# A change to a kernel

A Trainium2 kernel in Tile for eight cores. Each change is traced through the code before it is run; then its result is given, and at the end why.

## The inputs

From the reference program:

~~~python
D_MODEL = 2048
BATCH = 1
SEQ = 512
DEPTH = 1
CHUNK = 64
N_META = 16
FRONT_PAD = CHUNK - N_META
Q_BLOCK = 128
EPS = 1e-6
RET_WIDTH = D_MODEL // 2
RET_DV = 128
RET_HEADS = RET_WIDTH // RET_DV
RET_DK = 128
RET_QK = RET_HEADS * RET_DK
DIFF_WIDTH = D_MODEL // 2
DIFF_DH = 64
DIFF_DV = 2 * DIFF_DH
DIFF_HEADS = DIFF_WIDTH // DIFF_DV
DIFF_QK = DIFF_HEADS * 2 * DIFF_DH
MIX_WIDTH = RET_WIDTH + DIFF_WIDTH
IN_SIZES = [RET_QK, RET_QK, RET_WIDTH, RET_WIDTH, DIFF_QK, DIFF_QK, DIFF_WIDTH, DIFF_WIDTH]
IN_WIDTH = sum(IN_SIZES)
kernel_name = 'hymba_retention_diffattn_chunk_causal'
_drawn_inputs = setup_float32
def setup_float32(seed: int = 0) -> dict:
    key = jax.random.key(0)
    ks = jax.random.split(key, 13)
    f32 = jnp.float32
    return {
        'x': jax.random.normal(ks[0], (BATCH, SEQ, D_MODEL), f32),
        'meta_tokens': jax.random.normal(ks[1], (N_META, D_MODEL), f32),
        'norm_g': 1.0 + 0.01 * jax.random.normal(ks[2], (DEPTH, D_MODEL), f32),
        'w_in': jax.random.normal(ks[3], (DEPTH, D_MODEL, IN_WIDTH), f32) * D_MODEL ** -0.5,
        'w_out': jax.random.normal(ks[4], (DEPTH, MIX_WIDTH, D_MODEL), f32) * MIX_WIDTH ** -0.5,
        'ret_norm_g': 1.0 + 0.01 * jax.random.normal(ks[5], (DEPTH, RET_WIDTH), f32),
        'diff_norm_g': 1.0 + 0.01 * jax.random.normal(ks[6], (DEPTH, DIFF_WIDTH), f32),
        'lambda_q1': 0.1 * jax.random.normal(ks[7], (DEPTH, DIFF_DH), f32),
        'lambda_k1': 0.1 * jax.random.normal(ks[8], (DEPTH, DIFF_DH), f32),
        'lambda_q2': 0.1 * jax.random.normal(ks[9], (DEPTH, DIFF_DH), f32),
        'lambda_k2': 0.1 * jax.random.normal(ks[10], (DEPTH, DIFF_DH), f32),
        'final_norm_g': 1.0 + 0.01 * jax.random.normal(ks[11], (D_MODEL,), f32),
    }
def setup_float32(seed=0):
    import zlib
    import numpy as np
    out = dict(_drawn_inputs(seed))
    spreads = {}
    factors = {'norm_g': 5.747,
     'ret_norm_g': 55.812,
     'diff_norm_g': 64.0,
     'lambda_q1': 26.864,
     'lambda_k1': 41.952,
     'lambda_q2': 28.925,
     'lambda_k2': 43.862,
     'final_norm_g': 33.7}
    for name, (base, spread) in spreads.items():
        noise = np.random.default_rng([zlib.crc32(name.encode()), seed]).standard_normal(out[name].shape)
        drawn = base * np.exp(spread * noise) if base else spread * noise
        out[name] = __import__('jax').numpy.asarray(drawn.astype(out[name].dtype))
    for name, factor in factors.items():
        out[name] = (out[name] * factor).astype(out[name].dtype)
    return out
def setup_inputs():
    return {k: jnp.asarray(v).astype(jnp.bfloat16) for k, v in setup_float32(0).items()}
~~~

## The kernel

This version passes the check below.

~~~python
import numpy as np
import ml_dtypes
import concourse.bass as bass
from concourse import mybir
from concourse.libnrt import PhysicalAddress, logical_to_physical_core_id
from concourse.replica_groups import get_dma_mask_from_physical
BF = mybir.dt.bfloat16
U16 = mybir.dt.uint16
F32 = mybir.dt.float32
ACT = mybir.ActivationFunctionType
ALU = mybir.AluOpType
AX = mybir.AxisListType
D = 2048
KT = 16
NM = 16
PIECES = ((0, 2), (2, 4), (4, 8), (8, 12), (12, 14), (14, 16))
EPS = 1e-6
LAM_INIT = 0.8 - 0.6 * float(np.exp(-0.3 * 0))
NEG = -1e30
OCLIP = 2.0**66
OVER = 2.0**108
FSC = 2.0**-22
LMAX = 88.7
LAMCLIP = 2.0**115
def input_shard_spec():
    return {
        "x": (None, ("core_a", "core_b", "hbm"), None),
        "w_out": (None, None, ("core_a", "core_b", "hbm")),
        "ret_norm_g": (None, ("core_a", "core_b", "hbm")),
        "diff_norm_g": (None, ("core_a", "core_b", "hbm")),
        "final_norm_g": (("core_a", "core_b", "hbm"),),
    }
def _tables():
    bf = ml_dtypes.bfloat16
    p = np.arange(128)
    tab = np.zeros((8, 128, 1152), np.float32)
    lin = np.zeros((8, 2, 528), np.float32)
    pos = 48 + np.arange(528)
    for h in range(8):
        s8 = 2.0 ** (2 - h)
        t, s = p[:, None], p[None, :]
        c = np.where(s > t, -2.0 * s8 * (s - t), 0.0)
        c = np.where((t < 64) & (s >= 64), NEG, c)
        tab[h, :, :128] = c
        lg = np.log(np.float32(1.0 - 2.0 ** (-5.0 - h)))
        s, tt = p[:, None], np.arange(512)[None, :]
        dec = np.exp(lg * np.abs(tt - s)) * 128.0**-0.5
        dec = np.where((s >= 64) & (tt < 64), 0.0, dec)
        tab[h, :, 128:640] = dec
        tab[h, :NM, 640:] = np.exp(lg * ((64 + np.arange(512))[None, :] - (48 + np.arange(NM))[:, None])) * 128.0**-0.5
        lin[h, 0] = s8 * 64 * (pos // 64)
        lin[h, 1] = s8 * (pos % 64)
    return tab.astype(bf), lin.astype(bf)
def kernel(tc, ins, outs):
    nc = tc.nc
    out = outs[0]
    x, w_in, w_out = ins["x"], ins["w_in"], ins["w_out"]
    tab_np, lin_np = _tables()
    tab_d = nc.inline_tensor(tab_np, name="tab_const")
    lin_d = nc.inline_tensor(lin_np, name="lin_const")
    def after(inst, other, why):
        tc.add_manual_dep(inst.ins, other.ins.name, mybir.DependencyInfo(mybir.DependencyClass.Sync, mybir.DependencyReason.DATA), reason=why)
    with (
        tc.sbuf_pool(name="const", bufs=1) as cp,
        tc.sbuf_pool(name="work", bufs=3) as wk,
        tc.psum_pool(name="ptr", bufs=2) as ptr,
        tc.psum_pool(name="ppp", bufs=3) as ppp,
        tc.psum_pool(name="pat", bufs=3) as pat,
        tc.manual_schedule(),
    ):
        def psT(shape, nm, dt=BF):
            return ptr.tile(shape, dt, name=nm, tag="tr")
        def psP(shape, nm):
            return ppp.tile(shape, F32, name=nm, tag="pp")
        def psA(shape, nm):
            return pat.tile(shape, F32, name=nm, tag="at")
        xl = cp.tile([80, D], BF, name="xl")
        gv = cp.tile([16, 128], BF, name="gv")
        hgain = cp.tile([128, 2], BF, name="hgain")
        ws = {g: cp.tile([128, KT, 128], BF, name=f"w_{g}") for g in ("rq", "rk", "dq", "dk")}
        wv = cp.tile([128, KT, 256], BF, name="wv")
        wg = cp.tile([128, KT, 256], BF, name="wg")
        wo = cp.tile([128, KT, 256], BF, name="wo")
        tab = cp.tile([128, 1024], BF, name="tab")
        tabc = cp.tile([128, 128], BF, name="tabc")
        xa = cp.tile([64, 8, 256], BF, name="xa")
        xs = cp.tile([128, 4, 256], BF, name="xs")
        gfin = cp.tile([128, 256], BF, name="gfin")
        lqk = cp.tile([1, 4, 64], BF, name="lqk")
        qd0 = cp.tile([128, 512], BF, name="qd0")
        qd1 = cp.tile([128, 512], BF, name="qd1")
        kd0 = cp.tile([128, 528], BF, name="kd0")
        kd1 = cp.tile([128, 528], BF, name="kd1")
        xq = [cp.tile([128, k1 - k0, 528], BF, name=f"xq{q}") for q, (k0, k1) in enumerate(PIECES)]
        mineq = [cp.tile([128, k1 - k0, 64], BF, name=f"mineq{q}") for q, (k0, k1) in enumerate(PIECES)]
        rbc = cp.tile([128, 528], F32, name="rbc")
        rcol = cp.tile([128, 5], F32, name="rcol")
        rs2 = cp.tile([128, 1], F32, name="rs2")
        twin = cp.tile([64, 2, 64], F32, name="twin")
        dup = cp.tile([128, 64], BF, name="dup")
        rc8 = cp.tile([128, 8], F32, name="rc8")
        scl = cp.tile([128, 8, 2], F32, name="scl")
        rhl = cp.tile([128, 8], BF, name="rhl")
        dhl = cp.tile([128, 8, 64], BF, name="dhl")
        oneb = cp.tile([128, 128], BF, name="oneb")
        ev = [cp.tile([128, 8, 2, 128], BF, name=f"ev{i}") for i in range(4)]
        mine = [cp.tile([128, 2, 128], BF, name=f"mine{i}") for i in range(4)]
        fin = [cp.tile([128, 8, 260 if i == 3 else 258], U16, name=f"fin{i}") for i in range(4)]
        def wload(dst, sec, k0=0, k1=KT):
            src = w_in[0, k0 * 128:k1 * 128, bass.ds(pid * 128 + sec * 1024, 128)].rearrange("(k p) c -> p k c", p=128)
            return nc.sync.dma_start(out=dst, in_=src)
        nc.scalar.dma_start(out=xl[0:64, :], in_=x[0, :, :])
        nc.scalar.dma_start(out=gv[0:16, :], in_=ins["norm_g"][0, :].rearrange("(k p) -> k p", p=128))
        nc.scalar.dma_start(out=xl[64:80, :], in_=ins["meta_tokens"][:, :])
        idf = cp.tile([128, 128], F32, name="idf")
        idb = cp.tile([128, 128], BF, name="idb")
        onesf = cp.tile([128, 128], F32, name="onesf")
        mhalf = cp.tile([128, 2], F32, name="mhalf")
        vmT = cp.tile([128, 2, 128], BF, name="vmT")
        nc.gpsimd.memset(idf[:], 0.0)
        nc.gpsimd.affine_select(out=idf[:], in_=idf[:], compare_op=ALU.not_equal, fill=1.0, base=0, pattern=[[-1, 128]], channel_multiplier=1)
        groups = [list(range(8))]
        with tc.collective(replica_groups=groups, shared_outs=[t[:] for t in xq + ev + fin + [xa, rc8]], sems=14) as cc:
            here = pid = nc.partition_id()
            wload(ws["dq"][:, 0:8, :], 4, 0, 8)
            wload(ws["dk"][:, 0:4, :], 5, 0, 4)
            for j, nm in enumerate(("lambda_q1", "lambda_k1", "lambda_q2", "lambda_k2")):
                nc.sync.dma_start(out=lqk[:, j, :], in_=ins[nm][:, :])
            nc.scalar.preload_act_table(ACT.Exp)
            nc.vector.tensor_copy(out=idb[:], in_=idf[:])
            nc.vector.memset(mhalf[:], -0.5)
            nc.vector.memset(onesf[:], 1.0)
            nc.vector.memset(oneb[:], 1.0)
            nc.vector.tensor_copy(out=twin[:], in_=idf[0:64, 0:64].unsqueeze(1).to_broadcast([64, 2, 64]))
            nc.vector.tensor_tensor(out=dup[:], in0=idb[:, 0:64], in1=idb[:, 64:128], op=ALU.add)
            nc.vector.memset(kd1[0:64, :], 0.0)
            gT = cp.tile([128, 18], F32, name="gT")
            ssq = cp.tile([80, 1], F32, name="ssq")
            rs = cp.tile([80, 1], F32, name="rs")
            junk = cp.tile([80, D], BF, name="junk")
            nlam = cp.tile([128, 1], F32, name="nlam")
            dgx = cp.tile([80, 17], F32, name="dgx")
            acc = [psP([128, 512], "pj") for _ in range(3)] + [psA([128, 512], "pj")]
            def warm(n):
                for _ in range(n):
                    nc.tensor.matmul(acc[0][:, 0:128], lhsT=idb[:], rhs=idb[:], start=True, stop=True)
            warm(16)
            pg = psT([128, 16], "pg")
            nc.tensor.transpose(pg[:], gv[0:16, :], idb[0:16, 0:16])
            nc.vector.tensor_copy(out=gT[:, 0:16], in_=pg[:])
            nc.scalar.activation(out=junk[:], in_=xl[:], func=ACT.Square, accum_out=ssq[:])
            nc.vector.memset(dgx[:], 0.0)
            evq = []
            for q, (k0, k1) in enumerate(PIECES):
                n = k1 - k0
                if k0 % 4 == 0:
                    warm(6 * (k0 == 8))
                    pt = psT([128, 4, 64], "pt")
                    for k in range(k0, k0 + 4):
                        nc.tensor.transpose(pt[:, k - k0, :], xl[0:64, k * 128:(k + 1) * 128], idb[0:64, 0:64])
                o = k0 % 4
                gb = gT[:, k0:k1].unsqueeze(2).to_broadcast([128, n, 64])
                evq.append(nc.vector.tensor_tensor(out=mineq[q][:], in0=pt[:, o:o + n, :], in1=gb, op=ALU.mult))
            def send_x(q):
                inc = cc.remote_dma_broadcast_einops(xq[q][:, :, 16:528], mineq[q][:], remote_sem=cc.sems[q], repeat="R p k t -> S p k (R t)")
                cc.wait_inc(cc.sems[q], inc, acquire=[xq[q][:, :, 16:528]])
            for q in range(3):
                send_x(q)
            nc.vector.memset(qd1[0:64, :], 0.0)
            nc.vector.memset(qd1[0:2, :], 1.0)
            nc.gpsimd.tensor_scalar(out=rs[:], in0=ssq[:], scalar1=1.0 / D, scalar2=EPS, op0=ALU.mult, op1=ALU.add)
            nc.gpsimd.tensor_tensor(out=rs[:], in0=rs[:], in1=mhalf[0:80, 0:1], op=ALU.pow)
            diag = nc.vector.tensor_scalar(out=dgx[64:80, 0:16], in0=idf[64:80, 64:80], scalar1=rs[64:80, :], scalar2=None, op0=ALU.mult)
            nc.gpsimd.memset(rcol[:], 1.0)
            def meta():
                ptm = psT([128, 16, 16], "ptm")
                for k in range(KT):
                    nc.tensor.transpose(ptm[:, k, :], xl[64:80, k * 128:(k + 1) * 128], idb[64:80, 64:80])
                send_stats()
                send_x(3)
                for q, (k0, k1) in enumerate(PIECES):
                    gm = gT[:, k0:k1].unsqueeze(2).to_broadcast([128, k1 - k0, 16])
                    done = nc.vector.tensor_tensor(out=xq[q][:, :, 0:16], in0=ptm[:, k0:k1, :], in1=gm, op=ALU.mult)
                return done
            def lam():
                lneg = dgx[0:1, 16:17]
                lexp = cp.tile([1, 2], F32, name="lexp")
                lsum = cp.tile([1, 2], F32, name="lsum")
                ljunk = cp.tile([1, 64], F32, name="ljunk")
                for j in range(2):
                    nc.vector.scalar_tensor_tensor(out=ljunk[:], in0=lqk[:, 2 * j, :], scalar=1.0, in1=lqk[:, 2 * j + 1, :], op0=ALU.mult, op1=ALU.mult, accum_out=lsum[:, j:j + 1])
                nc.vector.tensor_scalar_min(out=lsum[:], in0=lsum[:], scalar1=LMAX)
                nc.scalar.activation(out=lexp[:], in_=lsum[:], func=ACT.Exp)
                nc.vector.scalar_tensor_tensor(out=lneg, in0=lexp[:, 1:2], scalar=-LAM_INIT, in1=lexp[:, 0:1], op0=ALU.add, op1=ALU.subtract)
                nc.vector.tensor_scalar(out=lneg, in0=lneg, scalar1=LAMCLIP, scalar2=-LAMCLIP, op0=ALU.min, op1=ALU.max)
            def spread():
                pr = psA([128, 17], "pr")
                nc.tensor.matmul(pr[:], lhsT=onesf[0:80, :], rhs=dgx[:], start=True, stop=True)
                done = nc.vector.tensor_copy(out=rbc[:, 0:16], in_=pr[:, 0:16])
                nc.vector.tensor_copy(out=nlam[:], in_=pr[:, 16:17])
                return done
            def send_stats():
                pr = psA([128, 1], "prs")
                nc.tensor.matmul(pr[:], lhsT=twin[:].rearrange("p a b -> p (a b)"), rhs=rs[0:64, :], start=True, stop=True)
                nc.vector.tensor_copy(out=rs2[:], in_=pr[:])
                inc = cc.remote_dma_broadcast_einops(rc8[:], rs2[:], remote_sem=cc.sems[6], repeat="R p o -> S p (R o)")
                cc.wait_inc(cc.sems[6], inc, acquire=[rc8[:]])
            def spread_x():
                nc.vector.tensor_copy(out=rhl[:], in_=rc8[:])
                nc.vector.tensor_tensor(out=rhl[64:128, :], in0=rc8[64:128, :], in1=rhl[64:128, :], op=ALU.subtract)
                nc.vector.tensor_tensor(out=dhl[:], in0=dup[:].unsqueeze(1).to_broadcast([128, 8, 64]), in1=rhl[:].unsqueeze(2).to_broadcast([128, 8, 64]), op=ALU.mult)
                pr = psA([128, 512], "prx")
                nc.tensor.matmul(pr[:], lhsT=oneb[:], rhs=dhl[:].rearrange("p r t -> p (r t)"), start=True, stop=True)
                nc.scalar.copy(out=rbc[:, 16:528], in_=pr[:])
                nc.vector.memset(qd0[64:128, :], 1.0)
                nc.vector.memset(scl[:], FSC * FSC)
            after(wload(ws["dk"][:, 4:8, :], 5, 4, 8), evq[2], "between the x quarters")
            wload(ws["dq"][:, 8:12, :], 4, 8, 12)
            rqT = cp.tile([128, 512], BF, name="rqT")
            rkT = cp.tile([128, 528], BF, name="rkT")
            def xcol(k, a, n):
                q = next(q for q, (k0, k1) in enumerate(PIECES) if k < k1)
                return xq[q][:, k - PIECES[q][0], a:a + n]
            QSPAN = ((16, 256), (272, 256))
            KSPAN = ((0, 272), (272, 256))
            def proj_T(ps, w, span, k0, k1):
                a, n = span
                for k in range(k0, k1):
                    mm = nc.tensor.matmul(ps[:, 0:n], lhsT=w[:, k, :], rhs=xcol(k, a, n), start=k == 0, stop=k == KT - 1)
                return mm
            def evac(dst, ps, p0, p1, span, c0):
                a, n = span
                nc.vector.tensor_tensor(out=dst[p0:p1, c0:c0 + n], in0=ps[p0:p1, 0:n], in1=rbc[p0:p1, a:a + n], op=ALU.mult)
            def evac2(dsts, ps, span, c0):
                a, n = span
                raw = cp.tile([128, n], F32, name=f"raw{c0}")
                nc.scalar.copy(out=raw[:], in_=ps[:, 0:n])
                for p0, dst in zip((0, 64), dsts):
                    nc.gpsimd.tensor_tensor(out=dst[p0:p0 + 64, c0:c0 + n], in0=raw[p0:p0 + 64, :], in1=rbc[p0:p0 + 64, a:a + n], op=ALU.mult)
            plan = [("dq", QSPAN[0]), ("dk", KSPAN[0]), ("dk", KSPAN[1]), ("dq", QSPAN[1])]
            for q, (k0, k1) in enumerate(PIECES):
                for p, m in {0: ((0, 0), (0, 3)), 1: ((1, 0), (1, 3), (0, 1), (0, 2), (1, 1), (1, 2))}.get(q, [(q, m) for m in ((0, 3, 1, 2) if q < 5 else (0, 3))]):
                    k0, k1 = PIECES[p]
                    if q == 3 and m == 1:
                        spread_x()
                    if q == 2 and m == 1:
                        sent = spread()
                        after(nc.gpsimd.memset(vmT[:], 0.0), sent, "behind the x exchange")
                        send_x(4)
                        after(wload(ws["dk"][:, 12:14, :], 5, 12, 14), sent, "behind the x exchange")
                        wload(ws["dq"][:, 14:16, :], 4, 14, 16)
                        wload(ws["dk"][:, 14:15, :], 5, 14, 15)
                    mm = proj_T(acc[m], ws[plan[m][0]], plan[m][1], k0, k1)
                    if q == 3 and m == 0:
                        after(nc.gpsimd.memset(vmT[:, :, 16:17], 0.0), mm, "behind the weights")
                        send_x(5)
                    if q == 3 and m == 3:
                        last = mm
                if q == 0:
                    cols = meta()
                    lam()
                    after(wload(ws["dk"][:, 8:12, :], 5, 8, 12), cols, "between the x quarters")
                    wload(ws["dq"][:, 12:14, :], 4, 12, 14)
                    nc.sync.dma_start(out=kd0[64:66, :], in_=lin_d[bass.ds(pid, 1), :, :].rearrange("o p f -> (o p) f"))
                    nc.sync.dma_start(out=kd1[0:2, :], in_=lin_d[bass.ds(pid, 1), :, :].rearrange("o p f -> (o p) f"))
            after(wload(ws["dk"][:, 15:16, :], 5, 15, 16), last, "behind the x exchange")
            for k in (14, 15):
                for m in (1, 2):
                    proj_T(acc[m], ws[plan[m][0]], plan[m][1], k, k + 1)
            wload(ws["rk"][:, 0:2, :], 1, 0, 2)
            wload(ws["rk"][:, 2:4, :], 1, 2, 4)
            wload(ws["rk"][:, 4:8, :], 1, 4, 8)
            nc.sync.dma_start(out=tabc[:], in_=tab_d[bass.ds(pid, 1), :, 0:128].rearrange("o p f -> (o p) f"))
            wload(ws["rk"][:, 8:12, :], 1, 8, 12)
            wload(ws["rk"][:, 12:16, :], 1, 12, 16)
            for k in (0, 8):
                wload(ws["rq"][:, k:k + 8, :], 0, k, k + 8)
            for k in (0, 8):
                wload(wv[:, k:k + 8, 0:128], 2, k, k + 8)
                wload(wv[:, k:k + 8, 128:256], 6, k, k + 8)
            nc.sync.dma_start(out=tab[:], in_=tab_d[bass.ds(pid, 1), :, 128:1152].rearrange("o p f -> (o p) f"))
            nc.sync.dma_start(out=hgain[:, 0:1], in_=ins["ret_norm_g"][0, :].rearrange("(p o) -> p o", o=1))
            nc.sync.dma_start(out=hgain[:, 1:2], in_=ins["diff_norm_g"][0, :].rearrange("(p o) -> p o", o=1))
            for h in range(2):
                nc.sync.dma_start(out=rcol[64 * h:64 * h + 64, 0:4], in_=rc8[0:64, h::2])
            nc.sync.dma_start(out=rcol[0:16, 4:5], in_=rs[64:80, :])
            wload(wg[:, :, 0:128], 3)
            wload(wg[:, :, 128:256], 7)
            nc.sync.dma_start(out=wo[:], in_=w_out[0].rearrange("(k p) c -> p k c", p=128))
            nc.sync.dma_start(out=gfin[:], in_=ins["final_norm_g"].rearrange("(o c) -> o c", o=1).to_broadcast([128, 256]))
            AT = {}
            ST = {}
            def scores(i, comps, pools):
                nk = 16 + 128 * (i + 1)
                pieces = [(0, nk)] if nk <= 512 else [(0, 272), (272, nk)]
                if 0 in comps:
                    ST[i] = (wk.tile([128, 2, 2], F32, name="l", tag="l", bufs=4), {}, len(pieces))
                l, P, npc = ST[i]
                ps, mx, bias = {}, {}, {}
                for c in comps:
                    q, k, kp = (qd0, kd0, 66) if c == 0 else (qd1, kd1, 128)
                    for j, (a, b) in enumerate(pieces):
                        ps[c, j] = pools.pop(0)([128, 512], "sc")
                        nc.tensor.matmul(ps[c, j][:, 0:b - a], lhsT=q[0:kp, 128 * i:128 * i + 128], rhs=k[0:kp, a:b], start=True, stop=True)
                for c in comps:
                    a, b = pieces[-1]
                    diag = ps[c, npc - 1][:, b - a - 128:b - a]
                    nc.vector.tensor_tensor(out=diag, in0=diag, in1=tabc[:], op=ALU.add)
                for c in comps:
                    mx[c] = wk.tile([128, 2], F32, name="mx", tag="mx", bufs=4)
                    for j, (a, b) in enumerate(pieces):
                        nc.vector.tensor_reduce(out=mx[c][:, j:j + 1], in_=ps[c, j][:, 0:b - a], axis=AX.X, op=ALU.max)
                for c in comps:
                    bias[c] = wk.tile([128, 1], F32, name="bias", tag="bias", bufs=4)
                    if npc == 2:
                        nc.vector.tensor_scalar(out=bias[c][:], in0=mx[c][:, 0:1], scalar1=mx[c][:, 1:2], scalar2=-0.125, op0=ALU.max, op1=ALU.mult)
                    else:
                        nc.vector.tensor_scalar(out=bias[c][:], in0=mx[c][:, 0:1], scalar1=-0.125, scalar2=None, op0=ALU.mult)
                for c in comps:
                    P[c] = wk.tile([128, 528], BF, name=f"P{c}", tag=f"P{c}", bufs=3)
                    for j, (a, b) in enumerate(pieces):
                        nc.scalar.activation(out=P[c][:, a:b], in_=ps[c, j][:, 0:b - a], func=ACT.Exp, scale=0.125, bias=bias[c][:], accum_out=l[:, c, j:j + 1])
            CW = {}
            def weights(i):
                l, P, npc = ST[i]
                nk = 16 + 128 * (i + 1)
                r = wk.tile([128, 2], F32, name="r", tag="r", bufs=4)
                if npc == 2:
                    nc.vector.tensor_tensor(out=r[:], in0=l[:, :, 0], in1=l[:, :, 1], op=ALU.add)
                    nc.vector.reciprocal(out=r[:], in_=r[:])
                else:
                    nc.vector.reciprocal(out=r[:], in_=l[:, :, 0])
                t1 = wk.tile([128, 528], F32, name="t1", tag="t1", bufs=2)
                t0 = wk.tile([128, 528], F32, name="t0", tag="t0", bufs=2)
                cw = wk.tile([128, 528], BF, name="cw", tag="cw", bufs=3)
                nc.gpsimd.tensor_scalar(out=t1[:, 0:nk], in0=P[1][:, 0:nk], scalar1=r[:, 1:2], scalar2=nlam[:], op0=ALU.mult, op1=ALU.mult)
                nc.gpsimd.tensor_scalar(out=t0[:, 0:nk], in0=P[0][:, 0:nk], scalar1=r[:, 0:1], scalar2=None, op0=ALU.mult)
                nc.gpsimd.tensor_tensor(out=cw[:, 0:nk], in0=t0[:, 0:nk], in1=t1[:, 0:nk], op=ALU.add)
                CW[i] = cw
            def combine(i):
                at = cp.tile([128, 128 * (i + 2)], BF, name=f"at{i}")
                blocks = [0] + [16 + 128 * j for j in range(i + 1)]
                pt = psT([128, 128 * (i + 2)], "pat")
                for m, a in enumerate(blocks):
                    nc.tensor.transpose(pt[:, 128 * m:128 * m + 128], CW[i][:, a:a + 128], idb[:])
                nc.scalar.copy(out=at[:], in_=pt[:])
                AT[i] = at
            pk = [psT([128, 512], "pk", F32) for _ in range(2)]
            for k in (0, 2):
                for i in range(2):
                    proj_T(pk[i], ws["rk"], KSPAN[i], k, k + 2)
            evac(qd0, acc[0], 0, 64, QSPAN[0], 0)
            evac(kd0, acc[1], 0, 64, KSPAN[0], 0)
            evac(qd1, acc[0], 64, 128, QSPAN[0], 0)
            evac(kd1, acc[1], 64, 128, KSPAN[0], 0)
            evac2((qd0, qd1), acc[3], QSPAN[1], 256)
            evac2((kd0, kd1), acc[2], KSPAN[1], 272)
            scores(0, (0, 1), [psA, psA])
            proj_T(pk[0], ws["rk"], KSPAN[0], 4, 8)
            proj_T(pk[1], ws["rk"], KSPAN[1], 4, 8)
            scores(1, (0, 1), [psP, psP])
            proj_T(pk[0], ws["rk"], KSPAN[0], 8, 16)
            nc.scalar.copy(out=rkT[:, 0:272], in_=pk[0][:, 0:272])
            weights(0)
            scores(2, (0, 1), [psA, psA])
            proj_T(pk[1], ws["rk"], KSPAN[1], 8, 16)
            weights(1)
            nc.scalar.copy(out=rkT[:, 272:528], in_=pk[1][:, 0:256])
            pq = [psP([128, 512], "pq")]
            proj_T(pq[0], ws["rq"], QSPAN[0], 0, 8)
            scores(3, (0,), [psA, psP])
            weights(2)
            combine(0)
            proj_T(pq[0], ws["rq"], QSPAN[0], 8, 16)
            scores(3, (1,), [psA, psA])
            evac(rqT, pq[0], 0, 128, QSPAN[0], 0)
            pq.append(psP([128, 512], "pq"))
            proj_T(pq[1], ws["rq"], QSPAN[1], 0, 8)
            weights(3)
            combine(1)
            proj_T(pq[1], ws["rq"], QSPAN[1], 8, 16)
            evac(rqT, pq[1], 0, 128, QSPAN[1], 256)
            V = {}
            vm = cp.tile([128, 256], BF, name="vm")
            AR = {}
            PV = {}
            arm = cp.tile([128, 512], BF, name="arm")
            def values(i, k0=0, k1=KT):
                if k0 == 0:
                    PV[i] = psP([128, 512], "pv")
                for k in range(k0, k1):
                    nc.tensor.matmul(PV[i][:, 0:256], lhsT=xcol(k, 16 + 128 * i, 128), rhs=wv[:, k, :], start=k == 0, stop=k == KT - 1)
                if k1 == KT:
                    v = cp.tile([128, 256], BF, name=f"v{i}")
                    nc.scalar.activation(out=v[:], in_=PV[i][:, 0:256], func=ACT.Copy, scale=rcol[:, i:i + 1])
                    V[i] = v
            def ret_scores(j):
                n = 512 - 128 * j
                ps = psA([128, 512], "rsc")
                nc.tensor.matmul(ps[:, 0:n], lhsT=rkT[:, 16 + 128 * j:144 + 128 * j], rhs=rqT[:, 128 * j:512], start=True, stop=True)
                ar = cp.tile([128, n], BF, name=f"ar{j}")
                nc.vector.scalar_tensor_tensor(out=ar[:], in0=ps[:, 0:n], scalar=rcol[:, j:j + 1], in1=tab[:, 0:n], op0=ALU.mult, op1=ALU.mult)
                AR[j] = ar
            values(0, 0, 8)
            ret_scores(0)
            values(0, 8, 16)
            combine(2)
            ret_scores(1)
            psm = psP([128, 2, 16], "pvm")
            for h in range(2):
                for k in range(KT):
                    nc.tensor.matmul(psm[:, h, :], lhsT=wv[:, k, 128 * h:128 * h + 128], rhs=xcol(k, 0, 16), start=k == 0, stop=k == KT - 1)
            nc.vector.tensor_tensor(out=vmT[:, :, 0:16], in0=psm[:], in1=rbc[:, 0:16].unsqueeze(1).to_broadcast([128, 2, 16]), op=ALU.mult)
            ps = psA([128, 512], "rscm")
            nc.tensor.matmul(ps[:], lhsT=rkT[:, 0:128], rhs=rqT[:], start=True, stop=True)
            nc.vector.scalar_tensor_tensor(out=arm[:], in0=ps[:], scalar=rcol[:, 4:5], in1=tab[:, 512:1024], op0=ALU.mult, op1=ALU.mult)
            nc.vector.tensor_scalar(out=gT[:, 16:17], in0=hgain[:, 0:1], scalar1=0.5, scalar2=None, op0=ALU.mult)
            nc.vector.tensor_scalar(out=gT[:, 17:18], in0=hgain[:, 1:2], scalar1=0.5 * (1.0 - LAM_INIT), scalar2=None, op0=ALU.mult)
            values(1, 0, 8)
            pt = psT([128, 2, 128], "pvt")
            for h in range(2):
                nc.tensor.transpose(pt[:, h, :], vmT[:, h, :], idb[:])
            nc.scalar.copy(out=vm[:], in_=pt[:].rearrange("p h e -> p (h e)"))
            ret_scores(2)
            ret_scores(3)
            values(1, 8, 16)
            onT = [cp.tile([128, 2, 128], BF, name=f"onT{i}") for i in range(4)]
            ON = {}
            def attend(i):
                at = AT[i]
                po = psA([128, 256], "po")
                nc.tensor.matmul(po[:, 128:256], lhsT=at[:, 0:128], rhs=vm[:, 128:256], start=True, stop=False)
                for j in range(i + 1):
                    nc.tensor.matmul(po[:, 128:256], lhsT=at[:, 128 * (j + 1):128 * (j + 2)], rhs=V[j][:, 128:256], start=False, stop=j == i)
                nc.tensor.matmul(po[:, 0:128], lhsT=arm[:, 128 * i:128 * i + 128], rhs=vm[:, 0:128], start=True, stop=False)
                for j in range(i + 1):
                    nc.tensor.matmul(po[:, 0:128], lhsT=AR[j][:, 128 * (i - j):128 * (i - j) + 128], rhs=V[j][:, 0:128], start=False, stop=j == i)
                st = wk.tile([128, 6], F32, name="st", tag="st", bufs=4)
                mv = wk.tile([128, 3], F32, name="mv", tag="mv", bufs=4)
                sc = wk.tile([128, 2], F32, name="sc2", tag="sc2", bufs=4)
                jk = wk.tile([128, 128], F32, name="jk", tag="jk", bufs=2)
                dss = wk.tile([128, 1], F32, name="dss", tag="dss", bufs=4)
                od = wk.tile([128, 128], F32, name="od", tag="od", bufs=2)
                on = wk.tile([128, 256], BF, name="on", tag="on", bufs=2)
                nc.vector.tensor_scalar(out=od[:], in0=po[:, 128:256], scalar1=OCLIP, scalar2=-OCLIP, op0=ALU.min, op1=ALU.max)
                nc.scalar.activation(out=jk[:], in_=od[:], func=ACT.Square, scale=2.0**-10, accum_out=dss[:])
                nc.vector.bn_stats(out=st[:], in_=po[:, 0:128])
                nc.vector.bn_aggr(out=mv[:, 0:2], in_=st[:])
                nc.vector.tensor_scalar(out=mv[:, 2:3], in0=dss[:], scalar1=OVER, scalar2=2.0**13, op0=ALU.min, op1=ALU.mult)
                nc.vector.tensor_scalar(out=sc[:], in0=mv[:, 1:3], scalar1=EPS, scalar2=None, op0=ALU.add)
                nc.gpsimd.tensor_tensor(out=sc[:], in0=sc[:], in1=mhalf[:], op=ALU.pow)
                nc.vector.scalar_tensor_tensor(out=sc[:, 1:2], in0=dss[:], scalar=OVER, in1=sc[:, 1:2], op0=ALU.is_lt, op1=ALU.mult)
                nc.vector.tensor_scalar(out=on[:, 128:256], in0=od[:], scalar1=sc[:, 1:2], scalar2=None, op0=ALU.mult)
                nc.vector.tensor_scalar(out=on[:, 0:128], in0=po[:, 0:128], scalar1=mv[:, 0:1], scalar2=sc[:, 0:1], op0=ALU.subtract, op1=ALU.mult)
                ON[i] = on
            def turn(i):
                pt = psT([128, 2, 128], "pon")
                for h in range(2):
                    nc.tensor.transpose(pt[:, h, :], ON[i][:, 128 * h:128 * h + 128], idb[:])
                for h in range(2):
                    nc.scalar.activation(out=onT[i][:, h, :], in_=pt[:, h, :], func=ACT.Copy, scale=gT[:, 16 + h:17 + h])
            PG = {}
            def gate_mm(i, h):
                if h == 0:
                    PG[i] = psP([128, 2, 128], "pgate")
                for k in range(KT):
                    nc.tensor.matmul(PG[i][:, h, :], lhsT=wg[:, k, 128 * h:128 * h + 128], rhs=xcol(k, 16 + 128 * i, 128), start=k == 0, stop=k == KT - 1)
            def gate_mix(i):
                a = 16 + 128 * i
                z = wk.tile([128, 2, 128], BF, name="z", tag="z", bufs=2)
                th = wk.tile([128, 2, 128], BF, name="th", tag="th", bufs=2)
                zo = wk.tile([128, 2, 128], BF, name="zo", tag="zo", bufs=2)
                nc.vector.tensor_tensor(out=z[:], in0=PG[i][:], in1=rbc[:, a:a + 128].unsqueeze(1).to_broadcast([128, 2, 128]), op=ALU.mult)
                nc.scalar.activation(out=th[:], in_=z[:], func=ACT.Tanh, scale=0.5)
                nc.vector.tensor_tensor(out=zo[:], in0=z[:], in1=onT[i][:], op=ALU.mult)
                nc.vector.scalar_tensor_tensor(out=mine[i][:], in0=th[:], scalar=1.0, in1=zo[:], op0=ALU.add, op1=ALU.mult)
                j = min(i, 2)
                EVS.setdefault(j, []).append(cc.remote_dma_broadcast_einops(ev[i][:].rearrange("p r h t -> p r (h t)"), mine[i][:].rearrange("p h t -> p (h t)"), remote_sem=cc.sems[7 + j], repeat="R p f -> S p R f"))
                if i != 2:
                    cc.wait_inc(cc.sems[7 + j], sum(EVS[j]), acquire=[[ev[0][:], xa[:]], [ev[1][:]], None, [ev[2][:], ev[3][:]]][i])
                if i == 0:
                    for h in range(2):
                        nc.sync.dma_start(out=xs[64 * h:64 * h + 64, :, :], in_=xa[:, h::2, :])
            PY = {}
            COLS = (((0, 256),), ((0, 208), (208, 48)))
            def outproj(i, h=0):
                c0, w = COLS[i == 3][h]
                py = psP([128, 256], "py")
                if i == 3:
                    nc.tensor.matmul(py[:, 0:w], lhsT=idb[:], rhs=xs[:, i, c0:c0 + w], start=True, stop=False)
                for k in range(KT):
                    nc.tensor.matmul(py[:, 0:w], lhsT=ev[i][:, k % 8, k // 8, :], rhs=wo[:, k, c0:c0 + w], start=i < 3 and k == 0, stop=k == KT - 1)
                y = py
                if i < 3:
                    y = wk.tile([128, 256], F32, name="y", tag="y", bufs=2)
                    nc.vector.tensor_tensor(out=y[:], in0=py[:, 0:256], in1=xs[:, i, :], op=ALU.add)
                PY[i, h] = y
                if i == 3 and h == 0:
                    gain(i)
                if h == 0:
                    hj = wk.tile([128, 256], BF, name="hj", tag="hj", bufs=2)
                    nc.scalar.activation(out=hj[:, 0:w], in_=y[:, 0:w], func=ACT.Square, scale=D**-0.5, accum_out=fin[i][:, 0, 256:258].bitcast(F32))
            def gain(i, h=0):
                c0, w = COLS[i == 3][h]
                y = PY[i, h]
                if h == 1:
                    yc = wk.tile([128, 48], F32, name="yc", tag="yc", bufs=1)
                    hj = wk.tile([128, 48], F32, name="hk", tag="hk", bufs=1)
                    nc.vector.tensor_copy(out=yc[:], in_=y[:, 0:w])
                nc.vector.tensor_tensor(out=fin[i][:, 0, c0:c0 + w].bitcast(BF), in0=y[:, 0:w], in1=gfin[:, c0:c0 + w], op=ALU.mult)
                if h == 1:
                    nc.vector.scalar_tensor_tensor(out=hj[:], in0=yc[:], scalar=1.0 / D, in1=yc[:], op0=ALU.mult, op1=ALU.mult, accum_out=fin[i][:, 0, 258:260].bitcast(F32))
            def gather(tiles):
                for arm in tc.SwitchCoreId([mybir.EngineType.Pool], n=128):
                    me = arm.logical % 8
                    if me == 0:
                        continue
                    to = logical_to_physical_core_id(arm.logical - me, 0, trn_type="TRN2")
                    pa = PhysicalAddress.from_phys(to)
                    for i in tiles:
                        cc.remote_dma(fin[i][:, me, :], fin[i][:, 0, :], remote_sem=cc.sems[10 + i], pid=pa.pnc, routing_id=pa.rid, dma_engine_mask=get_dma_mask_from_physical(arm.pa.phys, to))
            FS = {}
            def factor(i):
                cc.wait_inc(cc.sems[10 + i], 80, acquire=[fin[i][:, 1:, :]])
                fs = wk.tile([128, 1], F32, name="fs", tag="fs", bufs=4)
                nh = 2 if i == 3 else 1
                sq = wk.tile([128, 8, nh], F32, name="sq", tag="sq", bufs=2)
                nc.vector.scalar_tensor_tensor(out=sq[:], in0=fin[i][:, :, 256:].bitcast(F32), scalar=EPS / (8 * nh), in1=scl[:, :, 0:nh], op0=ALU.add, op1=ALU.mult, accum_out=fs[:])
                if i == 0:
                    nc.gpsimd.tensor_tensor(out=fs[:], in0=fs[:], in1=mhalf[:, 0:1], op=ALU.pow)
                else:
                    nc.vector.reciprocal(out=fs[:], in_=fs[:])
                    nc.scalar.activation(out=fs[:], in_=fs[:], func=ACT.Sqrt)
                FS[i] = fs
            def store(i, a, b, eng, issue=nc.sync):
                ot = wk.tile([128, 8, 256], BF, name="ot", tag="ot", bufs=10)
                src, dst = fin[i][:, a:b, 0:256].bitcast(BF), ot[:, 0:b - a, :]
                if eng is nc.scalar:
                    nc.scalar.activation(out=dst, in_=src, func=ACT.Copy, scale=FS[i][:])
                else:
                    nc.vector.tensor_scalar(out=dst, in0=src, scalar1=FS[i][:], scalar2=None, op0=ALU.mult)
                rows = out[0, 128 * i:128 * i + 128, :].rearrange("p (r f) -> p r f", r=8)
                issue.dma_start(out=rows[:, a:b, :], in_=dst)
            OT = {}
            attend(0)
            EVS = {0: [cc.remote_dma_broadcast_einops(xa[:], xl[0:64, :].rearrange("p (s f) -> p s f", s=8), remote_sem=cc.sems[7], rearrange="R p S f -> S p R f")]}
            values(2)
            combine(3)
            attend(1)
            values(3)
            turn(0)
            attend(2)
            gate_mm(0, 0)
            turn(1)
            attend(3)
            gate_mm(0, 1)
            gate_mix(0)
            turn(2)
            gate_mm(1, 0)
            gate_mm(1, 1)
            gate_mix(1)
            gate_mm(2, 0)
            turn(3)
            gate_mm(2, 1)
            gate_mix(2)
            gate_mm(3, 0)
            gate_mm(3, 1)
            gate_mix(3)
            nc.vector.tensor_scalar(out=gfin[:], in0=gfin[:], scalar1=FSC, scalar2=None, op0=ALU.mult)
            nc.scalar.preload_act_table(ACT.Sqrt)
            outproj(0)
            gain(0)
            outproj(1)
            gain(1)
            gather((0, 1))
            with tc.If(here == 0):
                factor(0)
            outproj(2)
            with tc.If(here == 0):
                store(0, 0, 8, nc.vector)
            gain(2)
            with tc.If(here == 0):
                factor(1)
                store(1, 0, 4, nc.vector)
                store(1, 4, 8, nc.scalar)
            outproj(3, 0)
            outproj(3, 1)
            gain(3, 1)
            gather((2, 3))
            with tc.If(here == 0):
                factor(2)
                store(2, 0, 4, nc.vector)
                store(2, 4, 8, nc.vector)
                factor(3)
                store(3, 0, 2, nc.vector)
                store(3, 6, 8, nc.scalar, nc.scalar)
                store(3, 2, 6, nc.vector)
~~~

## The check

Each version is built for the chip and then run in the instruction-level simulator with its race detector on. The run must end, and the outputs must be finite and agree with the reference within bounds. A version can fail by a data race, a semaphore race, a deadlock, NaN or inf, wrong values, a read of memory that it has not written, or a refusal by the build. The simulator fills memory that was never written with NaN and refuses most reads of bytes that still belong to an earlier tile. Tile gives a tile its slot at its first write; tiles of one tag take their slots in the order in which the code first writes them, while other ready work may be reordered; a deadlock over slots is found when the kernel is built.

## Change 1, to the kernel above

~~~diff
--- before.py
+++ after.py
@@ -474,11 +474,11 @@
                 nc.scalar.activation(out=th[:], in_=z[:], func=ACT.Tanh, scale=0.5)
                 nc.vector.tensor_tensor(out=zo[:], in0=z[:], in1=onT[i][:], op=ALU.mult)
                 nc.vector.scalar_tensor_tensor(out=mine[i][:], in0=th[:], scalar=1.0, in1=zo[:], op0=ALU.add, op1=ALU.mult)
-                j = min(i, 2)
-                EVS.setdefault(j, []).append(cc.remote_dma_broadcast_einops(ev[i][:].rearrange("p r h t -> p r (h t)"), mine[i][:].rearrange("p h t -> p (h t)"), remote_sem=cc.sems[7 + j], repeat="R p f -> S p R f"))
-                if i != 2:
-                    cc.wait_inc(cc.sems[7 + j], sum(EVS[j]), acquire=[[ev[0][:], xa[:]], [ev[1][:]], None, [ev[2][:], ev[3][:]]][i])
-                if i == 0:
+                j = max(i, 1)
+                EVS.setdefault(j, []).append(cc.remote_dma_broadcast_einops(ev[i][:].rearrange("p r h t -> p r (h t)"), mine[i][:].rearrange("p h t -> p (h t)"), remote_sem=cc.sems[6 + j], repeat="R p f -> S p R f"))
+                if i > 0:
+                    cc.wait_inc(cc.sems[6 + j], sum(EVS[j]), acquire=[ev[0][:], ev[1][:], xa[:]] if i == 1 else [ev[i][:]])
+                if i == 1:
                     for h in range(2):
                         nc.sync.dma_start(out=xs[64 * h:64 * h + 64, :, :], in_=xa[:, h::2, :])
             PY = {}
@@ -543,7 +543,7 @@
                 issue.dma_start(out=rows[:, a:b, :], in_=dst)
             OT = {}
             attend(0)
-            EVS = {0: [cc.remote_dma_broadcast_einops(xa[:], xl[0:64, :].rearrange("p (s f) -> p s f", s=8), remote_sem=cc.sems[7], rearrange="R p S f -> S p R f")]}
+            EVS = {1: [cc.remote_dma_broadcast_einops(xa[:], xl[0:64, :].rearrange("p (s f) -> p s f", s=8), remote_sem=cc.sems[7], rearrange="R p S f -> S p R f")]}
             values(2)
             combine(3)
             attend(1)
~~~

### Trace

1. The diff, hunk by hunk.
 - Hunk 1a: `j` goes from `min(i, 2)` to `max(i, 1)`, and the semaphore index from `7 + j` to `6 + j`. This touches sems 7, 8, 9 and the `EVS` keys.
 - Hunk 1b: the wait condition goes from `i != 2` to `i > 0`, with new acquire lists over `ev[0..3]` and `xa`.
 - Hunk 1c: the two `xs` loads move from i == 0 to i == 1.
 - Hunk 2: the key of the `xa` broadcast in `EVS` goes from 0 to 1; it still increments `cc.sems[7]`.
 - No tile, shape, pool tag or PSUM bank changes.

2. Semaphore indices by hand.
 - i=0: j=1, sem 7. i=1: j=1, sem 7. i=2: j=2, sem 8. i=3: j=3, sem 9.
 - The `xa` send is on sem 7.
 - Other users: `send_x(q)` uses 0 to 5, `send_stats` uses 6, and `gather` uses 10 to 13. With `sems=14` every index is in range and no group is shared with an unrelated exchange.

3. `EVS` contents.
 - `EVS = {1: [xa inc]}` is built before the first `gate_mix`.
 - At i=0, `setdefault(1, []).append` gives [xa, ev0]. At i=1 it gives [xa, ev0, ev1].
 - Keys 2 and 3 start empty and get one entry each.
 - The waits are therefore sem 7 for the sum of three, sem 8 for ev2's increment, and sem 9 for ev3's. A stale key 0 would drop the xa share, but nothing uses key 0 now.

4. Can sem 7 reach its wait value while one of its three transfers is unfinished? The Trainium skill's DMA page warns that transfers in flight sharing a semaphore can fill each other's count, and that only the full increment proves landing. The only wait on sem 7 is `sum(EVS[1])`, which equals every increment ever sent to it: xa, ev0 and ev1 from all senders. There is no earlier partial threshold, since `if i > 0` skips i=0. A fast peer's ev1 cannot replace a slow peer's ev0, because the total needs both. ev2 goes to sem 8, so even a peer far ahead adds nothing to sem 7. This closes, as do the single-use sems 8 and 9.

5. Who reads data whose wait was removed or moved?
 - `xa` is read by `nc.sync.dma_start(out=xs[...], in_=xa[:, h::2, :])`, now under `if i == 1` directly after the wait whose list contains `xa[:]`.
 - `ev[0]` is read first in `outproj(0)`, which is written after `gate_mix(3)`. The wait at i=1 names `ev[0][:]`, so that read is covered.
 - `ev[1]` is in the same list. `ev[2]` is acquired at i=2 and `ev[3]` at i=3 by `[ev[i][:]]`. `outproj(2)` and `outproj(3, h)` follow.
 - All five regions are acquired exactly once.

6. `xs` itself: the first read is `in1=xs[:, i, :]` in `outproj(0)`, after both loads are written. Each load fills 64 partitions, h=0 and h=1, so all 128 partitions and all four blocks are written. Tile's dependency on `xs` carries the order from the DMA to VectorE. No NaN remains there.

7. Are the send sources still intact with longer flight? `mine[i]` is four separate tiles of the bufs=1 pool, each written once by `gate_mix(i)`. `xl` is written only by the opening loads. Nothing overwrites a source while xa, ev0 and ev1 are all outstanding.

8. Could the new waits form a cycle across cores? On each core the order is: send xa, send ev0, send ev1, wait 7, send ev2, wait 8, send ev3, wait 9. The sem 7 wait needs only sends written before it on every peer. The sem 8 wait needs peers' ev2, which follows only their sem 7 wait. ev3 now waits behind sem 8, but no peer's ev2 depends on ev3. By induction all cores advance.

9. Could a blocked queue starve a producer? If the wait holds Pool, the Pool work for `attend(0..3)`, the `pow` lines, is written before `gate_mix(1)`. The gate path's computation uses TensorE, VectorE and ScalarE only. The sync queue holds only the `xs` loads there, and the stores come much later. No stall becomes circular.

10. Descriptor room: up to three broadcasts may be outstanding instead of two. An ev send has 128 rows of 512 bytes to 8 cores, about 1,024 runs. At 16 bytes each that is about 16 KiB per side, against the skill's 16 KiB per partition over 16 partitions for a ring. An x piece of four k-tiles already makes about 4,096 such runs. The growth is small.

11. Forecast: the change regroups the waits consistently, with no count left short and no early reader. The riskiest new access is the `xs` load from `xa` together with the late read of `ev[0]`. Both are closed by `acquire=[ev[0][:], ev[1][:], xa[:]] if i == 1` with the full sum. The version should pass.

Verdict before the run: it passes the check (chance of passing: 92 in 100).

### Result

The version passed the check.

## Why change 1 passed

A near version failed with a semaphore race:

~~~text
concourse.bass_interp.WorkerRaceCondition: Worker process crashed during simulation: 1 (exit code 1)
Worker 1 raised bass_rust.SemaphoreRace: PE (I-4173) waits for semaphore $110 collective_9_88 >= 16, which can be met by core 0 (I-1087) (incremented it to 2), core 6 (I-1087) (incremented it to 4), core 5 (I-1087) (incremented it to 6), core 4 (I-1087) (incremented it to 8), core 7 (I-1087) (incremented it to 10), core 2 (I-1087) (incremented it to 12), core 1 (I-1087) (incremented it to 14), core 2 (I-1146) (incremented it to 30) and also by core 1 (I-1144) (incremented it to 62): on hardware the wait may pass after either.
~~~

From that version to this one:

~~~diff
--- before.py
+++ after.py
@@ -121,5 +121,5 @@
         nc.gpsimd.affine_select(out=idf[:], in_=idf[:], compare_op=ALU.not_equal, fill=1.0, base=0, pattern=[[-1, 128]], channel_multiplier=1)
         groups = [list(range(8))]
-        with tc.collective(replica_groups=groups, shared_outs=[t[:] for t in xq + ev + fin + [xa, rc8]], sems=13) as cc:
+        with tc.collective(replica_groups=groups, shared_outs=[t[:] for t in xq + ev + fin + [xa, rc8]], sems=14) as cc:
             here = pid = nc.partition_id()
             wload(ws["dq"][:, 0:8, :], 4, 0, 8)
@@ -519,8 +519,8 @@
                     pa = PhysicalAddress.from_phys(to)
                     for i in tiles:
-                        cc.remote_dma(fin[i][:, me, :], fin[i][:, 0, :], remote_sem=cc.sems[9 + i], pid=pa.pnc, routing_id=pa.rid, dma_engine_mask=get_dma_mask_from_physical(arm.pa.phys, to))
+                        cc.remote_dma(fin[i][:, me, :], fin[i][:, 0, :], remote_sem=cc.sems[10 + i], pid=pa.pnc, routing_id=pa.rid, dma_engine_mask=get_dma_mask_from_physical(arm.pa.phys, to))
             FS = {}
             def factor(i):
-                cc.wait_inc(cc.sems[9 + i], 80, acquire=[fin[i][:, 1:, :]])
+                cc.wait_inc(cc.sems[10 + i], 80, acquire=[fin[i][:, 1:, :]])
                 fs = wk.tile([128, 1], F32, name="fs", tag="fs", bufs=4)
                 nh = 2 if i == 3 else 1
~~~

The place where this could most easily break is semaphore slot 9. At i=3, `j = max(i, 1)` gives 3, so ev3's broadcast increments `cc.sems[6 + j]`, which is slot 9, and `ev[3]` is released at that broadcast's count alone. The wait is safe only if nothing else can add to slot 9 before that count is complete. `remote_sem=cc.sems[10 + i]` keeps the gathers on slots 10 to 13, and `sems=14` supplies them.

The near version had `sems=13` and `cc.sems[9 + i]`, so the gather of tile 0 also incremented slot 9. Its message fits. Seven cores' I-1087 add 2 each and reach 14, and core 3's is absent. Then core 2's I-1146 lifts the count to 30, past the 16 that a PE instruction waits for. In that version only ev3's broadcast, which adds 2 per sender, and the gather of tile 0 reach slot 9. So I-1087 is the broadcast, I-1146 a gather send, and the PE instruction an `outproj(3)` matmul that could read `ev[3]` without core 3's slice: nothing orders a peer's gather of tile 0 after core 3's ev3.

The deciding rule comes from the message: two different sets of increments must not be able to meet one wait. The DMA page's warning about shared semaphores agrees.

Slot 7 carries xa, ev0 and ev1, but its single threshold `sum(EVS[1])` needs all three. The acquire list covers `ev[0][:], ev[1][:], xa[:]` before the `xs` loads and `outproj`.

On a chip. No chip run of this version is shown, and a pass in the simulator leaves that open.

The trace in hindsight. Steps 2 and 4 decided it: slots 7, 8 and 9 against gathers on 10 to 13, and one full threshold on slot 7.

Step 8 is false in "On each core the order is: send xa, send ev0, send ev1, wait 7, send ev2, wait 8", in "which follows only their sem 7 wait" and in "ev3 now waits behind sem 8". `wait_inc` by default executes nothing, so here no send stands behind it; the later accesses to the acquired buffers wait.

Step 10's "up to three broadcasts may be outstanding instead of two" is false for the same reason: these waits capped the sends neither before nor after.

Step 9 rested on a guess, "If the wait holds Pool"; it does not.

The pass settles the doubt about cycles in the simulator only; nothing shown says whether the simulator counts descriptor room.

To carry over. When exchanges are regrouped over collective semaphores, list every user of each slot, gathers included, and check that each wait's threshold equals all the increments that can reach its slot, except those ordered after the wait or after the increments it counts.
